# A change to a kernel

A Trainium2 kernel in raw Bass. Each change is traced through the code before it is run; then its result is given, and at the end why.

## The inputs

From the reference program:

~~~python
D_MODEL = 1024
BATCH = 1
SEQ = 512
DEPTH = 1
D_MIX = D_MODEL
A_HEADS = 8
A_HEAD_DIM = 64
A_WIDTH = A_HEADS * A_HEAD_DIM
IDX_HEADS = 8
IDX_DIM = 32
TOPK_MAX = 256
B_HEADS = 8
B_NOPE_DIM = 64
B_ROPE_DIM = 32
B_V_DIM = 64
B_WIDTH = B_HEADS * B_V_DIM
Q_LORA = 256
KV_LORA = 128
ROPE_THETA = 10000.0
Q_BLOCK = 128
DEEPNORM_ALPHA = (2 * DEPTH) ** 0.25
DEEPNORM_BETA = (8 * DEPTH) ** -0.25
LN_EPS = 1e-5
RMS_EPS = 1e-6
IN_SPLITS = (A_WIDTH, A_WIDTH, A_WIDTH, A_WIDTH, IDX_HEADS * IDX_DIM, IDX_DIM, IDX_HEADS,
             Q_LORA, KV_LORA, B_ROPE_DIM, B_WIDTH)
D_IN = sum(IN_SPLITS)
kernel_name = "hymba_dsa_mla_deepnorm_layer"
_drawn_inputs = setup_inputs
def setup_inputs(seed: int = 0) -> dict:
    key = jax.random.key(seed)
    ks = jax.random.split(key, 10)
    x = jax.random.normal(ks[0], (BATCH, SEQ, D_MODEL), jnp.float32)
    positions = jnp.broadcast_to(jnp.arange(SEQ, dtype=jnp.int32), (BATCH, SEQ))
    col_scale = jnp.concatenate([
        jnp.ones((2 * A_WIDTH,), jnp.float32),
        jnp.full((A_WIDTH,), DEEPNORM_BETA, jnp.float32),
        jnp.ones((D_IN - 3 * A_WIDTH,), jnp.float32)])
    w_in = jax.random.normal(ks[1], (DEPTH, D_MODEL, D_IN), jnp.float32) * (D_MODEL ** -0.5) * col_scale
    q_norm_g = 1.0 + 0.01 * jax.random.normal(ks[2], (DEPTH, Q_LORA), jnp.float32)
    w_uq = jax.random.normal(ks[3], (DEPTH, Q_LORA, B_HEADS * (B_NOPE_DIM + B_ROPE_DIM)), jnp.float32) * (Q_LORA ** -0.5)
    kv_norm_g = 1.0 + 0.01 * jax.random.normal(ks[4], (DEPTH, KV_LORA), jnp.float32)
    ukv_scale = jnp.concatenate([jnp.ones((B_NOPE_DIM,), jnp.float32),
                                 jnp.full((B_V_DIM,), DEEPNORM_BETA, jnp.float32)])
    w_ukv = (jax.random.normal(ks[5], (DEPTH, KV_LORA, B_HEADS, B_NOPE_DIM + B_V_DIM), jnp.float32)
             * (KV_LORA ** -0.5) * ukv_scale).reshape(DEPTH, KV_LORA, B_HEADS * (B_NOPE_DIM + B_V_DIM))
    w_out = jax.random.normal(ks[6], (DEPTH, D_MIX, D_MODEL), jnp.float32) * (D_MIX ** -0.5) * DEEPNORM_BETA
    ln_g = 1.0 + 0.01 * jax.random.normal(ks[7], (DEPTH, D_MODEL), jnp.float32)
    ln_b = 0.01 * jax.random.normal(ks[8], (DEPTH, D_MODEL), jnp.float32)
    return {"x": x, "positions": positions, "w_in": w_in, "q_norm_g": q_norm_g,
            "w_uq": w_uq, "kv_norm_g": kv_norm_g, "w_ukv": w_ukv, "w_out": w_out,
            "ln_g": ln_g, "ln_b": ln_b}
def setup_inputs(seed=0):
    import zlib
    import numpy as np
    out = dict(_drawn_inputs(seed))
    spreads = {}
    factors = {'q_norm_g': 8.0, 'w_uq': 3.33, 'kv_norm_g': 8.0, 'ln_g': 5.73, 'ln_b': 5.982}
    for name, (base, spread) in spreads.items():
        noise = np.random.default_rng([zlib.crc32(name.encode()), seed]).standard_normal(out[name].shape)
        drawn = base * np.exp(spread * noise) if base else spread * noise
        out[name] = __import__('jax').numpy.asarray(drawn.astype(out[name].dtype))
    for name, factor in factors.items():
        out[name] = (out[name] * factor).astype(out[name].dtype)
    return out
~~~

## The kernel

This version passes the check below. Parts that the changes do not touch are left out, as marked.

~~~python
import numpy as np
import concourse.bass as bass
from concourse import mybir
from contextlib import ExitStack
P = 128
SEQ, D_MODEL = 512, 1024
TT = SEQ // P
KT = D_MODEL // P
A_HEADS, A_DIM = 8, 64
A_WIDTH = A_HEADS * A_DIM
IDX_HEADS, IDX_DIM = 8, 32
TOP_K = min(256, SEQ // 4)
B_HEADS, NOPE, ROPE_D, V_DIM = 8, 64, 32, 64
B_QK = NOPE + ROPE_D
Q_LORA, KV_LORA = 256, 128
QL_T = Q_LORA // P
ALPHA = 2 ** 0.25
LN_EPS, RMS_EPS = 1e-5, 1e-6
BANK = 512
FREQ_A, FREQ_B = A_DIM // 2, ROPE_D // 2
NFREQ = FREQ_A + FREQ_B
NEG = -3.0e38
TAKEN = -3.3e38
def build(nc, x, xT, positions, freqs, w_in, q_norm_g, w_uq, kv_norm_g, w_ukv, w_out, ln_g, ln_b, out):
    f32, f32r, i32 = mybir.dt.float32, mybir.dt.float32r, mybir.dt.int32
    ACT, ALU = mybir.ActivationFunctionType, mybir.AluOpType
    c0 = 4 * A_WIDTH
    N_IDX = IDX_HEADS * IDX_DIM + IDX_DIM + IDX_HEADS
    N_LAT = Q_LORA + KV_LORA + ROPE_D
    GROUPS = [(c0, N_IDX), (c0 + N_IDX, N_LAT), (0, BANK), (A_WIDTH, BANK), (2 * A_WIDTH, BANK),
              (3 * A_WIDTH, BANK), (c0 + N_IDX + N_LAT, BANK)]
    G_IDX, G_LAT, G_Q, G_K, G_V, G_GA, G_GB = range(7)
    NG = len(GROUPS)
# ... lines 34 to 37 left out
    LOADS = [(w_in_v[:, 2 * q:2 * q + 2, c:c + n], n) for c, n in GROUPS for q in range(KT // 2)]
    C_UQN = 2 * len(LOADS)
    LOADS.append((w_uq_v[:, :, 0:B_HEADS * NOPE], B_HEADS * NOPE))
    C_UQP = 2 * len(LOADS)
    LOADS.append((w_uq_v[:, :, B_HEADS * NOPE:B_HEADS * B_QK], B_HEADS * ROPE_D))
    C_UKN = 2 * len(LOADS)
    C_UKV = C_UKN + 1
    LOADS.append((w_ukv_v, BANK))
    C_OUT = 2 * len(LOADS)
    LOADS += [(w_out_v[:, k], BANK) for k in range(KT)]
    NCHUNK = 2 * len(LOADS)
    RING = 8
    RPAIR = RING // 2
    def width(c):
        return LOADS[c // 2][1]
    ORDER = [3, 2, 1, 0]
    HEADS = A_HEADS
    NU_A = TT * HEADS
    NU = 2 * NU_A
    NPASS = 2 * TT
    def unit(u):
        v, h = divmod(u, HEADS)
        m = ORDER[v % TT]
        return v, m, h, (m + 1) * P
    O_AFTER = [NU_A + HEADS * (i + 1) + OT_AT - T_LAG for i in range(TT - 1)] + [NU]
    slots = []
    for u in range(NU + 1):
        if u < NU:
            slots.append(u)
        for i in range(TT):
            for b in range(2):
                if u == O_AFTER[i] + b * (i < TT - 1):
                    slots.append((i, b))
    OUT_AT = [NU_A + HEADS * (i + 1) + OT_AT + 2 for i in range(TT)]
    slot_of = {x: n for n, x in enumerate(slots)}
    base = -(-nc.sbuf_base // 64) * 64
    def sb(name, kib, shape, dt=f32):
        return nc.alloc_sbuf_tensor_at(name, shape, dt, offset=base + int(kib * 1024))
    x_hi = sb("x_hi", 0, [P, KT, SEQ], f32r)
    x_lo = sb("x_lo", 16, [P, KT, SEQ], f32r)
    qbT = sb("qbT", 0, [B_QK, B_HEADS, SEQ])
    kaT_swap = sb("kaT_swap", 16, [P, A_HEADS, SEQ], f32r)
    wo_lo_a = sb("wo_lo_a", 16, [P, KT // 2, 2, BANK], f32r)
    w_hi = sb("w_hi", 32, [P, RING, BANK], f32r)
    w_lo = sb("w_lo", 48, [P, RING, BANK], f32r)
    wo_hi = sb("wo_hi", 32, [P, KT, 2, BANK], f32r)
    w_raw = sb("w_raw", 64, [P, RING, BANK])
    qpe_tok = sb("qpe_tok", 76, [P, TT, B_HEADS * ROPE_D])
    x_res = sb("x_res", 64, [P, 2, D_MODEL])
    lng = sb("lng", 72, [P, D_MODEL])
    lnb = sb("lnb", 76, [P, D_MODEL])
    iqT = sb("iqT", 80, [P, IDX_HEADS, SEQ - P], f32r)
    ikT = sb("ikT", 92, [P, SEQ], f32r)
    latT_hi = sb("latT_hi", 80, [P, QL_T + 1, SEQ], f32r)
    latT_lo = sb("latT_lo", 86, [P, QL_T + 1, SEQ], f32r)
    oT0 = sb("oT0", 80, [P, 2, KT, P], f32r)
    o_norm = sb("o_norm", 92, [P, A_WIDTH])
    tmp = sb("tmp", 94, [P, 2, BANK])
    y = sb("y", 94, [P, D_MODEL])
    x_raw = sb("x_raw", 98, [P, KT, SEQ])
    iq_st = sb("iq_st", 98, [P, TT - 1, IDX_HEADS, 4, IDX_DIM])
    ik_st = sb("ik_st", 110, [P, TT, 4, IDX_DIM])
    q_st = sb("q_st", 98, [P, TT, A_HEADS, 2, A_DIM])
    kaT = sb("kaT", 98, [P, A_HEADS, SEQ], f32r)
    wo_lo_b = sb("wo_lo_b", 98, [P, KT // 2, 2, BANK], f32r)
    q_tok = sb("q_tok", 114, [P, TT, A_WIDTH])
    k_tok = sb("k_tok", 122, [P, TT, A_WIDTH])
    kbT = sb("kbT", 114, [B_QK, B_HEADS, SEQ])
    relu = sb("relu", 130, [P, 4, BANK])
    q_tmp = sb("q_tmp", 130, [P, 2, BANK])
    vb = sb("vb", 130, [P, TT, B_HEADS * V_DIM])
    idx_tok = sb("idx_tok", 138, [P, TT, N_IDX])
# ... lines 110 to 115 left out
    k_st = sb("k_st", 178, [P, TT, A_HEADS, 2, A_DIM])
    probs = sb("probs", 178, [P, NPROBS, BANK])
    trig_tmp = sb("trig_tmp", 178, [P, 2, 2 * TT * NFREQ])
    probsT = sb("probsT", 188, [P, 3, BANK])
    causal = sb("causal", 194, [P, SEQ])
    score = sb("score", 196, [P, (2 + 3 + 4) * P])
    trig = sb("trig", 200.5, [P, 2, TT, NFREQ])
    ident = sb("ident", 202, [P, P])
    kpe_tok = sb("kpe_tok", 202.5, [P, TT, ROPE_D])
    small = sb("small", 203, [P, 256])
    pos_i = sb("pos_i", 204, [P, TT], i32)
    freq_sb = sb("freq_sb", 204.25, [P, NFREQ])
    def wo_lo(k, half):
        return (wo_lo_a if k < KT // 2 else wo_lo_b)[:, k % (KT // 2), half]
    SCORE_AT = {1: 0, 2: 2 * P, 3: 5 * P}
    at = 0
    def col(n):
        nonlocal at
        at += n
        return small[:, at - n:at]
    pos_f, iw = col(TT), col(TT * IDX_HEADS)
    ssq, lat_r = col(2 * TT), col(2 * TT)
    gq, gkv = col(QL_T), col(1)
    top8 = col(8 * (TT - 1))
    neg_max, row_sum, rinv = col(8), col(NU), col(HEADS)
    stats, aggr, rstd = col(12), col(3), col(1)
    minus_half = col(2 * TT)
    with ExitStack() as ctx:
        ps = ctx.enter_context(nc.psum_tensor("ps", [P, 8, BANK], f32))
        acc, side = ps[:, 0:4], ps[:, 4:8]
        ps_o, ps_y, ps_s, ps_pT = ps[:, 0:2], ps[:, 2:4], ps[:, 4:6], ps[:, 6:8]
        def sem(name):
            return ctx.enter_context(nc.semaphore(name))
        x_loaded = [sem(f"x_loaded{i}") for i in range(5)]
        w_loaded = [sem(f"w_loaded{i}") for i in range(RPAIR)]
        pos_loaded, norm_g_loaded, ln_loaded = sem("pos_loaded"), sem("norm_g_loaded"), sem("ln_loaded")
        xres_loaded = [sem(f"xres_loaded{i}") for i in range(2)]
        kaT_swapped, kpe_copied, stored = sem("kaT_swapped"), sem("kpe_copied"), sem("stored")
        const_ready = sem("const_ready")
        x_hi_ready, x_lo_ready = sem("x_hi_ready"), sem("x_lo_ready")
# ... lines 156 to 173 left out
        scores_ready, masked_ready, probs_ready = sem("scores_ready"), sem("masked_ready"), sem("probs_ready")
        transposed, probsT_copied = sem("transposed"), sem("probsT_copied")
        pv_done = sem("pv_done")
        o_ps_read, o_ready = sem("o_ps_read"), sem("o_ready")
        oT_hi_ready, oT_lo_ready = sem("oT_hi_ready"), sem("oT_lo_ready")
        out_ps_ready, out_ps_read, y_ready = sem("out_ps_ready"), sem("out_ps_read"), sem("y_ready")
# ... lines 180 to 182 left out
        F_IQ, F_IK = 0, 2 * (TT - 1)
        F_LOGIT = F_IK + 1
        F_LAT = F_LOGIT + (TT - 1) * IDX_HEADS
        F_QT = F_LAT + QL_T + 1
        F_KT = F_QT + A_HEADS
        F_END = F_KT + A_HEADS
        A_QPE = NG * TT
        A_QN = A_QPE + TT
        A_KN = A_QN + 4
        A_VB = A_KN + 4
        A_END = A_VB + TT
        A_QPET, A_KPET = A_END + 2, A_END + 6
        def seen(n):
            return 2 * (n // 4)
        def last_seen(fills, bank):
            return seen([n for n in fills if n % 4 == bank][-1]) + 2
        ACC_LAST = [last_seen([*range(A_END), A_QPET, A_QPET + 1, A_KPET], b) for b in range(4)]
        SIDE_LAST = [last_seen(range(F_END), b) for b in range(4)]
        def wait_chunk_used(eng, c):
            g, k = divmod(c, KT)
            if k < KT - 1:
                eng.wait_ge(chunk_used, (KT - 1) * g + k + 1)
            else:
                eng.wait_ge(acc_ready, TT * (g + 1))
        def wait_tok(eng, g, m):
            eng.wait_ge(acc_read[m], 2 * (g + 1))
        def wait_wo_hi(eng, j):
            if j < RING:
                eng.wait_ge(wo_hi_ready, j + 1)
            else:
                eng.wait_ge(w_hi_ready, C_OUT + j - RING + 1)
        @block.sync
        def _(sp):
            def load(q):
                if q >= RPAIR and 2 * q < C_OUT + RING:
                    sp.wait_ge(w_lo_ready, 2 * (q - RPAIR) + 2)
                elif q >= RPAIR:
                    sp.wait_ge(w_lo_ready, C_OUT + q - RPAIR - C_OUT // 2 + 1)
                    sp.wait_ge(wo_lo_ready, q - RPAIR - C_OUT // 2 + 1)
                src, n = LOADS[q]
                s = 2 * (q % RPAIR)
                sp.dma_start(w_raw[:, s:s + 2, 0:n], src).then_inc(w_loaded[q % RPAIR], 16)
            xT_v = xT.rearrange("(k p) t -> p k t", p=P)
            for q, (a, b) in enumerate(((0, 1), (1, 2), (2, 4), (4, 6), (6, 8))):
                sp.dma_start(x_raw[:, a:b, :], xT_v[:, a:b, :]).then_inc(x_loaded[q], 16)
                if q >= 2:
                    load(q - 1)
                if q == 2:
                    sp.dma_start(pos_i[:, :], positions).then_inc(pos_loaded, 16)
                    sp.dma_start(freq_sb[:, :], freqs).then_inc(pos_loaded, 16)
            sp.dma_start(gq, q_norm_g).then_inc(norm_g_loaded, 16)
            sp.dma_start(gkv, kv_norm_g).then_inc(norm_g_loaded, 16)
            for q in range(RPAIR, C_OUT // 2):
                load(q)
            sp.wait_ge(acc_ready, NG * TT)
            for b in range(4):
                sp.wait_ge(side_read[b], SIDE_LAST[b])
            for a in range(2):
                sp.dma_start(kaT_swap[A_DIM * a:A_DIM * (a + 1)].bitcast(f32), kaT[A_DIM * (1 - a):A_DIM * (2 - a)].bitcast(f32)).then_inc(kaT_swapped, 16)
            sp.wait_ge(acc_ready, A_END + 2)
            for q in range(C_OUT // 2, C_OUT // 2 + RPAIR):
                load(q)
            sp.wait_ge(acc_read[2], ACC_LAST[2])
            sp.dma_start(kbT[NOPE:B_QK, 1:B_HEADS, :],
                         kbT[NOPE:B_QK, 0:1, :].broadcast_to([ROPE_D, B_HEADS - 1, SEQ])).then_inc(kpe_copied, 16)
            for q in range(C_OUT // 2 + RPAIR, len(LOADS)):
                load(q)
            sp.wait_ge(w_lo_ready, C_OUT + KT)
            sp.wait_ge(wo_lo_ready, KT)
            sp.dma_start(lng[:, :], ln_g.broadcast_to([P, D_MODEL])).then_inc(ln_loaded, 16)
            sp.dma_start(lnb[:, :], ln_b.broadcast_to([P, D_MODEL])).then_inc(ln_loaded, 16)
            for i in range(2):
                m = ORDER[i]
                sp.dma_start(x_res[:, i, :], x[m * P:(m + 1) * P, :]).then_inc(xres_loaded[i], 16)
            for i, m in enumerate(ORDER):
                for b in range(2):
                    cols = slice(BANK * b, BANK * (b + 1))
                    sp.wait_ge(y_ready, 2 * i + b + 1)
                    sp.dma_start(out[m * P:(m + 1) * P, cols], y[:, cols]).then_inc(stored, 16)
                if i + 2 < TT:
                    m2 = ORDER[i + 2]
                    sp.dma_start(x_res[:, i, :], x[m2 * P:(m2 + 1) * P, :]).then_inc(xres_loaded[i], 16)
            sp.wait_ge(stored, 32 * TT)
        @block.gpsimd
        def _(pool):
            pool.memset(warm[:, :], 0.0).then_inc(warm_ready, 1)
            pool.memset(causal[:, :], 0.0).then_inc(const_ready, 1)
            pool.memset(ident[:, :], 0.0).then_inc(const_ready, 1)
            pool.memset(minus_half, -0.5).then_inc(const_ready, 1)
            pool.wait_ge(const_ready, 3)
            pool.affine_select(out=causal[:, :], in_=causal[:, :], compare_op=ALU.is_ge, fill=NEG,
                               base=SEQ - P, pattern=[[-1, SEQ]], channel_multiplier=1).then_inc(const_ready, 1)
            pool.affine_select(out=ident[:, :], in_=ident[:, :], compare_op=ALU.not_equal, fill=1.0,
                               base=0, pattern=[[-1, P]], channel_multiplier=1).then_inc(const_ready, 1)
            def rotate_queries(m):
                wait_tok(pool, G_Q, m)
                if m == 0:
                    pool.wait_ge(trig_ready, 1)
                    pool.wait_ge(relu_used, (TT - 1) * IDX_HEADS)
                src, t1, t2 = (v.rearrange("p (h a f) -> p h a f", a=2, f=FREQ_A)
                               for v in (q_tok[:, m, :], q_tmp[:, 0, :], q_tmp[:, 1, :]))
                cos, sin = (trig[:, j, m, 0:FREQ_A].unsqueeze(1).broadcast_to([P, A_HEADS, FREQ_A]) for j in (1, 0))
                if m > 0:
                    pool.wait_ge(q_rotated, 2 * m)
                for a in range(2):
                    pool.tensor_tensor(t1[:, :, a], src[:, :, a], cos, ALU.mult).then_inc(q_step, 1)
                    pool.tensor_tensor(t2[:, :, a], src[:, :, 1 - a], sin, ALU.mult).then_inc(q_step, 1)
                pool.wait_ge(q_step, 4 * (m + 1))
                pool.tensor_tensor(src[:, :, 0], t1[:, :, 0], t2[:, :, 0], ALU.subtract).then_inc(q_rotated, 1)
                pool.tensor_tensor(src[:, :, 1], t1[:, :, 1], t2[:, :, 1], ALU.add).then_inc(q_rotated, 1)
            for c in range(C_OUT):
                n, s = width(c), c % RING
                pool.wait_ge(w_loaded[(c // 2) % RPAIR], 16 * (c // 2 // RPAIR + 1))
                pool.wait_ge(w_hi_ready, c + 1)
                pool.tensor_tensor(w_lo[:, s, 0:n], w_raw[:, s, 0:n], w_hi[:, s, 0:n], ALU.subtract).then_inc(w_lo_ready, 1)
                if c == KT * (G_Q + 1) - 1:
                    pool.wait_ge(const_ready, 5)
                    pool.wait_ge(lat_ms_ready, 1)
                    pool.tensor_tensor(lat_r, lat_r, minus_half, ALU.pow).then_inc(lat_rs_ready, 1)
                if c in Q_ROTATE_AT:
                    rotate_queries(Q_ROTATE_AT.index(c))
            for k in range(KT):
                c = C_OUT + 2 * k
                pool.wait_ge(w_loaded[(c // 2) % RPAIR], 16 * (c // 2 // RPAIR + 1))
                wait_wo_hi(pool, c - C_OUT)
                if k == 0:
                    pool.wait_ge(scores_ready, NU_A)
                pool.tensor_tensor(wo_lo(k, 0), w_raw[:, c % RING, :], wo_hi[:, k, 0], ALU.subtract).then_inc(w_lo_ready, 1)
            for i in range(TT):
                pool.wait_ge(var_ready, i + 1)
                pool.tensor_tensor(rstd, aggr[:, 2:3], minus_half[:, 0:1], ALU.pow).then_inc(rstd_ready, 1)
        @block.scalar
        def _(act):
            act.dma_start(w_raw[:, 0:2, 0:N_IDX], LOADS[0][0]).then_inc(w_loaded[0], 16)
            def split_hi(c):
                n, s = width(c), c % RING
                act.wait_ge(w_loaded[(c // 2) % RPAIR], 16 * (c // 2 // RPAIR + 1))
                if c >= C_OUT:
                    k, half = divmod(c - C_OUT, 2)
                    dst = wo_hi[:, k, half]
                else:
                    dst = w_hi[:, s, 0:n]
                    if c >= RING:
                        wait_chunk_used(act, c - RING)
                act.activation(dst, w_raw[:, s, 0:n], ACT.Copy).then_inc(w_hi_ready, 1)
            def evac_group(g):
                dst = {G_IDX: idx_tok, G_LAT: lat_tok, G_Q: q_tok, G_K: k_tok, G_V: va}.get(g, gate)
                off = A_WIDTH if g == G_GB else 0
                n = GROUPS[g][1]
                if g == G_GA:
                    act.wait_ge(relu_used, (TT - 1) * IDX_HEADS)
                    act.wait_ge(kpe_rotated, TT)
                    act.wait_ge(side_ready, F_LAT + QL_T + 1)
                for m in range(TT):
                    act.wait_ge(acc_ready, TT * g + m + 1)
                    act.activation(dst[:, m, off:off + n], acc[:, m, 0:n],
                                   ACT.Silu if g in (G_GA, G_GB) else ACT.Copy).then_inc(acc_read[m], 2)
            for k in range(KT):
                act.wait_ge(x_loaded[k if k < 2 else 1 + k // 2], 16)
                act.activation(x_hi[:, k, :], x_raw[:, k, :], ACT.Copy).then_inc(x_hi_ready, 1)
                split_hi(k)
            def evac_idxT(n):
                act.wait_ge(side_ready, n + 1)
                if n < F_IK:
                    m, quad = divmod(n, 2)
                    dst = iqT[:, 4 * quad:4 * quad + 4, m * P:(m + 1) * P]
                else:
                    dst = ikT[:, :].rearrange("p (a b) -> p a b", a=4)
                act.activation(dst, side[:, n % 4].rearrange("p (a b) -> p a b", a=4), ACT.Copy).then_inc(side_read[n % 4], 2)
            def relu_unit(i):
                n, N = F_LOGIT + i, (2 + i // IDX_HEADS) * P
                act.wait_ge(side_ready, n + 1)
                if i >= 4:
                    act.wait_ge(relu_used, i - 3)
                act.activation(relu[:, i % 4, 0:N], side[:, n % 4, 0:N], ACT.Relu, scale=IDX_DIM ** -0.5).then_inc(side_read[n % 4], 2)
            def evac_lat_hi():
                act.wait_ge(norm_g_loaded, 32)
                for t in range(QL_T + 1):
                    n = F_LAT + t
                    act.wait_ge(side_ready, n + 1)
                    act.activation(latT_hi[:, t, :], side[:, n % 4], ACT.Copy,
                                   scale=gq[:, t:t + 1] if t < QL_T else gkv).then_inc(lat_hi_ready, 1)
            def evac_qT(h):
                n = F_QT + h
                act.wait_ge(side_ready, n + 1)
                act.activation(qaT[:, h, :], side[:, n % 4], ACT.Copy).then_inc(side_read[n % 4], 2)
# ... lines 369 to 404 left out
            for first, dst in ((A_QN, qbT), (A_KN, kbT)):
                for p in range(4):
                    act.wait_ge(acc_ready, first + p + 1)
                    act.activation(dst[0:NOPE, 2 * p, :], acc[0:NOPE, p], ACT.Copy).then_inc(acc_read[p], 1)
            def evac_qpeT(j):
                quad, r = divmod(j, 2)
                act.wait_ge(acc_ready, A_END + quad + 1)
                ins = act.activation(qbT[NOPE:B_QK, 4 * quad + r, :], ps_y[32 * r:32 * r + 32, quad], ACT.Copy)
                if r == 1:
                    ins.then_inc(acc_read[2 + quad], 1)
            def exp_unit(u):
                N = unit(u)[3]
                act.wait_ge(masked_ready, u + 1)
                act.activation(probs[:, u % NPROBS, 0:N], probs[:, u % NPROBS, 0:N], ACT.Exp, bias=neg_max[:, u % 8:u % 8 + 1],
                               scale=-1.0, accum_out=row_sum[:, u:u + 1]).then_inc(probs_ready, 1)
# ... lines 420 to 424 left out
            def copy_probsT(u):
                N = unit(u)[3]
                act.wait_ge(transposed, slot_of[u] + 1)
                if u >= 3:
                    act.wait_ge(pv_done, u - 2)
                act.activation(probsT[:, u % 3, 0:N], ps_pT[:, slot_of[u] % 2, 0:N], ACT.Copy).then_inc(probsT_copied, 1)
            def copy_oT_hi(i, b):
                n = slot_of[i, b]
                if i >= 2 and b == 0:
                    act.wait_ge(out_ps_ready, 2 * (i - 1))
                act.wait_ge(transposed, n + 1)
                act.activation((oT0, oT1)[i % 2][:, 0, 4 * b:4 * b + 4, :],
                               ps_pT[:, n % 2].rearrange("p (a b) -> p a b", a=4), ACT.Copy).then_inc(oT_hi_ready, 1)
            for u in range(NU + T_LAG):
# ... lines 439 to 447 left out
                if u == PET_AT + 7:
                    act.wait_ge(acc_ready, A_END + 3)
                    act.activation(kbT[NOPE:B_QK, 0, :], ps_y[0:ROPE_D, 0], ACT.Copy).then_inc(acc_read[2], 2)
                if 0 <= u - WO_LATE < RING:
                    split_hi(C_OUT + RING + u - WO_LATE)
# ... lines 453 to 455 left out
        def _(dve):
            count = [0]
            def step(ins):
                ins.then_inc(dve_step, 1)
                count[0] += 1
                return count[0]
            def after(ins):
                dve.wait_ge(dve_step, step(ins))
            V = nc.vector
            def x_low(k):
                dve.wait_ge(x_loaded[k if k < 2 else 1 + k // 2], 16)
                dve.wait_ge(x_hi_ready, k + 1)
                V.tensor_tensor(x_lo[:, k, :], x_raw[:, k, :], x_hi[:, k, :], ALU.subtract).then_inc(x_lo_ready, 1)
# ... lines 469 to 472 left out
            ROUND = 1.5 * 2 ** 23
# ... lines 474 to 479 left out
            for half in range(2):
                dst = ang[:, half * nt:(half + 1) * nt].rearrange("p (t f) -> p t f", t=TT)
                last = step(V.tensor_tensor(dst, pos_f.unsqueeze(2).broadcast_to([P, TT, NFREQ]),
                                            freq_sb[:, :].unsqueeze(1).broadcast_to([P, TT, NFREQ]), ALU.mult))
            dve.wait_ge(dve_step, last)
            for half in range(2):
                s = slice(half * nt, (half + 1) * nt)
                last = step(V.tensor_scalar(turns[:, s], ang[:, s], float(1 / two_pi), 0.25 * half, ALU.mult, ALU.add))
            x_low(4)
            dve.wait_ge(dve_step, last)
            after(V.tensor_scalar(turns, turns, ROUND, ROUND, ALU.add, ALU.subtract))
            x_low(5)
# ... lines 492 to 496 left out
            V.tensor_scalar(ang, ang, 3.1415925, -3.1415925, ALU.min, ALU.max).then_inc(trig_arg_ready, 1)
            def rope(dst, src, m, heads, half, f0, wait=None):
                n = heads * 2 * half
                s4 = src.rearrange("p (h a f) -> p h a f", a=2, f=half)
# ... lines 501 to 505 left out
                for a in range(2):
                    step(V.tensor_tensor(t1[:, :, a], s4[:, :, a], cos, ALU.mult))
                    last = step(V.tensor_tensor(t2[:, :, a], s4[:, :, 1 - a], sin, ALU.mult))
                dve.wait_ge(dve_step, last)
                step(V.tensor_tensor(d4[:, :, 0], t1[:, :, 0], t2[:, :, 0], ALU.subtract))
                after(V.tensor_tensor(d4[:, :, 1], t1[:, :, 1], t2[:, :, 1], ALU.add))
# ... lines 512 to 519 left out
            for m in range(TT):
# ... lines 521 to 529 left out
                last = step(V.tensor_copy(kst[:, 0:2].bitcast(f32r), k3))
                dve.wait_ge(dve_step, last)
                if m > 0:
                    for a in (1, 3):
# ... lines 534 to 536 left out
            for m in range(TT):
                wait_tok(dve, G_LAT, m)
                for j, (a, b) in enumerate(((0, Q_LORA), (Q_LORA, Q_LORA + KV_LORA))):
                    src = lat_tok[:, m, a:b]
                    last = step(V.tensor_tensor_reduce(out=tmp[:, m % 2, a:b], in0=src, in1=src, scale=1.0, scalar=0.0,
                                                       op0=ALU.mult, op1=ALU.add, accum_out=ssq[:, 2 * m + j:2 * m + j + 1]))
                dve.wait_ge(dve_step, last)
            ssq2, lat_r2 = (v.rearrange("p (t j) -> p t j", j=2) for v in (ssq, lat_r))
            for j, n in enumerate((Q_LORA, KV_LORA)):
                last = step(V.tensor_scalar(lat_r2[:, :, j], ssq2[:, :, j], 1.0 / n, RMS_EPS, ALU.mult, ALU.add))
            dve.wait_ge(dve_step, last)
            dve.sem_inc(lat_ms_ready, 1)
            dve.wait_ge(lat_rs_ready, 1)
# ... lines 550 to 557 left out
            for i in range((TT - 1) * IDX_HEADS):
                m, h = 1 + i // IDX_HEADS, i % IDX_HEADS
                N = (m + 1) * P
# ... lines 561 to 580 left out
            for t in range(QL_T + 1):
                n = F_LAT + t
                dve.wait_ge(lat_hi_ready, t + 1)
                V.scalar_tensor_tensor(out=latT_lo[:, t, :], in0=side[:, n % 4], scalar=gq[:, t:t + 1] if t < QL_T else gkv,
                                       in1=latT_hi[:, t, :], op0=ALU.mult, op1=ALU.subtract).then_inc(side_read[n % 4], 2)
            def split_parts(dst, src, done):
                d, v = dst, src.rearrange("p (h d) -> p h d", d=A_DIM)
                after(V.tensor_copy(d[:, :, 0].bitcast(f32r), v))
                V.tensor_tensor(d[:, :, 1].bitcast(f32r), v, d[:, :, 0], ALU.subtract).then_inc(done, 1)
# ... lines 590 to 601 left out
            for first, dst in ((A_QN, qbT), (A_KN, kbT)):
                for p in range(4):
                    dve.wait_ge(acc_ready, first + p + 1)
                    V.tensor_copy(dst[0:NOPE, 2 * p + 1, :], acc[NOPE:P, p]).then_inc(acc_read[p], 1)
            def evac_qpeT(j):
                quad, r = divmod(j, 2)
                dve.wait_ge(acc_ready, A_END + quad + 1)
                ins = V.tensor_copy(qbT[NOPE:B_QK, 4 * quad + 2 + r, :], ps_y[64 + 32 * r:96 + 32 * r, quad])
                if r == 1:
                    ins.then_inc(acc_read[2 + quad], 1)
            def mask_unit(u):
# ... lines 613 to 621 left out
                V.tensor_tensor_reduce(out=probs[:, u % NPROBS, 0:N], in0=ps_s[:, u % 2, 0:N], in1=bias, scale=-scale,
                                       scalar=3.0e38, op0=ALU.add, op1=ALU.min,
                                       accum_out=neg_max[:, u % 8:u % 8 + 1]).then_inc(masked_ready, 1)
            def normalise(v):
                dve.wait_ge(pv_done, HEADS * (v + 1))
                after(V.reciprocal(rinv, row_sum[:, HEADS * v:HEADS * (v + 1)]))
                V.tensor_tensor(o_norm[:, :].rearrange("p (h d) -> p h d", h=HEADS),
                                ps_o[:, v % 2].rearrange("p (h d) -> p h d", h=HEADS),
                                rinv.unsqueeze(2).broadcast_to([P, HEADS, A_DIM]), ALU.mult).then_inc(o_ps_read, 1)
            def apply_gate(v):
                m = ORDER[v % TT]
                cols = slice(A_WIDTH * (v // TT), A_WIDTH * (v // TT + 1))
                dve.wait_ge(o_ps_read, v + 1)
                wait_tok(dve, G_GB if v >= TT else G_GA, m)
                V.tensor_tensor(gate[:, m, cols], o_norm[:, :], gate[:, m, cols], ALU.mult).then_inc(o_ready, 1)
            def copy_oT_lo(i, b):
                dst = (oT0, oT1)[i % 2]
                dve.wait_ge(oT_hi_ready, 2 * i + b + 1)
                V.tensor_tensor(dst[:, 1, 4 * b:4 * b + 4, :], ps_pT[:, slot_of[i, b] % 2].rearrange("p (a b) -> p a b", a=4),
                                dst[:, 0, 4 * b:4 * b + 4, :], ALU.subtract).then_inc(oT_lo_ready, 1)
            def wo_high(j):
                c = C_OUT + j
                dve.wait_ge(w_loaded[(c // 2) % RPAIR], 16 * (c // 2 // RPAIR + 1))
                if j == 0:
                    dve.wait_ge(acc_ready, A_END)
                V.tensor_copy(wo_hi[:, j // 2, j % 2], w_raw[:, c % RING, :]).then_inc(wo_hi_ready, 1)
            def wo_low(k):
                c = C_OUT + 2 * k + 1
                dve.wait_ge(w_loaded[(c // 2) % RPAIR], 16 * (c // 2 // RPAIR + 1))
                wait_wo_hi(dve, c - C_OUT)
                if k == 0:
                    dve.wait_ge(scores_ready, NU_A)
                V.tensor_tensor(wo_lo(k, 1), w_raw[:, c % RING, :], wo_hi[:, k, 1], ALU.subtract).then_inc(wo_lo_ready, 1)
            def ln_residual(i, b):
                src = ps_s if i == TT - 1 else ps_y
                cols = slice(BANK * b, BANK * (b + 1))
                if b == 0:
                    dve.wait_ge(xres_loaded[i % 2], 16 * (i // 2 + 1))
                    if i > 0:
                        dve.wait_ge(stored, 32 * i)
                dve.wait_ge(out_ps_ready, 2 * i + b + 1)
                V.scalar_tensor_tensor(out=y[:, cols], in0=x_res[:, i % 2, cols], scalar=ALPHA, in1=src[:, b],
                                       op0=ALU.mult, op1=ALU.add).then_inc(out_ps_read, 1)
                dve.wait_ge(out_ps_read, 2 * i + b + 1)
                step(V.bn_stats(stats[:, 6 * b:6 * b + 6], y[:, cols]))
            def ln_stats(i):
                dve.wait_ge(dve_step, count[0])
                after(V.bn_aggr(aggr[:, 0:2], stats))
                V.tensor_scalar(aggr[:, 2:3], aggr[:, 1:2], LN_EPS, None, ALU.add).then_inc(var_ready, 1)
            def ln_centre(i, b):
                cols = slice(BANK * b, BANK * (b + 1))
                if i == 0 and b == 0:
                    dve.wait_ge(ln_loaded, 32)
                step(V.scalar_tensor_tensor(out=y[:, cols], in0=y[:, cols], scalar=aggr[:, 0:1], in1=lng[:, cols],
                                            op0=ALU.subtract, op1=ALU.mult))
            def ln_scale(i, b):
                cols = slice(BANK * b, BANK * (b + 1))
                dve.wait_ge(dve_step, count[0])
                dve.wait_ge(rstd_ready, i + 1)
                V.scalar_tensor_tensor(out=y[:, cols], in0=y[:, cols], scalar=rstd, in1=lnb[:, cols],
                                       op0=ALU.mult, op1=ALU.add).then_inc(y_ready, 1)
            def ln_schedule(t):
                u = OUT_AT[t]
                return [(u + 5, lambda: ln_residual(t, 0)), (u + 8, lambda: ln_residual(t, 1)), (u + 9, lambda: ln_stats(t)),
                        (u + 9, lambda: ln_centre(t, 0)), (u + 10, lambda: ln_centre(t, 1)),
                        (u + 10, lambda: ln_scale(t, 0)), (u + 11, lambda: ln_scale(t, 1))]
            for u in range(NU):
                mask_unit(u)
                v, j = divmod(u, HEADS)
                i = v - TT
                if v > 0 and j == PV_LAG:
                    normalise(v - 1)
                if v > 0 and j == (PV_LAG + 1 if v <= TT else PV_LAG):
                    apply_gate(v - 1)
                if 0 < u <= TT:
# ... lines 697 to 701 left out
                if 0 <= u - WO_EARLY < RING:
                    wo_high(u - WO_EARLY)
                if 0 <= u - NU_A < 4:
                    wo_low(u - NU_A)
                if 0 <= u - WO_LATE - 3 < RING and (u - WO_LATE - 3) % 2 == 0:
                    wo_low(4 + (u - WO_LATE - 3) // 2)
                if 0 < i and OT_AT <= j < OT_AT + 2:
                    copy_oT_lo(i - 1, j - OT_AT)
                for t in range(TT - 2):
                    for at_u, take in ln_schedule(t):
                        if at_u == u:
                            take()
            normalise(NPASS - 1)
            apply_gate(NPASS - 1)
            for b in range(2):
                copy_oT_lo(TT - 1, b)
            for t in range(TT):
                for at_u, take in ln_schedule(t):
                    if at_u >= NU or t >= TT - 2:
                        take()
        @block.tensor
        def _(pe):
            mm = nc.tensor.matmul
            def products(dst, pairs, start, stop):
                for j, (a, b) in enumerate(pairs):
                    ins = mm(dst, a, b, start=start and j == 0, stop=stop and j == len(pairs) - 1)
                return ins
            def group(g, beside=None):
                n = GROUPS[g][1]
                for k in range(KT):
                    c = KT * g + k
                    s = c % RING
# ... lines 734 to 761 left out
            def fill(n):
                if n >= 4:
                    pe.wait_ge(side_read[n % 4], seen(n))
                return side[:, n % 4]
# ... lines 766 to 778 left out
            def idx_logits(i):
                m, h = 1 + i // IDX_HEADS, i % IDX_HEADS
                N = (m + 1) * P
                bank = fill(F_LOGIT + i)
                if i == 0:
                    for n in range(F_IK - 3, F_IK + 1):
                        pe.wait_ge(side_read[n % 4], seen(n) + 2)
                mm(bank[:, 0:N], iqT[:, h, (m - 1) * P:m * P], ikT[:, 0:N], start=True, stop=True).then_inc(side_ready, 1)
            def lat_transposes():
                pe.wait_ge(lat_normed, 2 * TT)
                for t in range(QL_T + 1):
                    bank = fill(F_LAT + t)
                    for m in range(TT):
                        ins = nc.tensor.transpose(bank[:, m * P:(m + 1) * P], lat_tok[:, m, t * P:(t + 1) * P], ident[:, :])
                    ins.then_inc(side_ready, 1)
            def a_transposes(first, src, h):
                bank = fill(first + h)
                for m in range(TT):
                    if h == 0:
                        pe.wait_ge(q_split if first == F_QT else k_split, m + 1)
                    ins = nc.tensor.transpose(bank[:, m * P:(m + 1) * P], src[:, m, h].rearrange("p a d -> p (a d)"), ident[:, :])
                ins.then_inc(side_ready, 1)
# ... lines 801 to 824 left out
            def wait_chunk(c):
                pe.wait_ge(w_hi_ready, c + 1)
                pe.wait_ge(w_lo_ready, c + 1)
# ... lines 828 to 847 left out
            for p in range(4):
                pe.wait_ge(acc_read[p], seen(A_KN + p))
                s, cols = C_UKN % RING, slice(p * P, (p + 1) * P)
                products(acc[:, p], ((w_hi[:, s, cols], latT_hi[:, QL_T, :]), (w_hi[:, s, cols], latT_lo[:, QL_T, :]),
                                     (w_lo[:, s, cols], latT_hi[:, QL_T, :])), True, True).then_inc(acc_ready, 1)
            def qpe_transposes():
                pe.wait_ge(qpe_rotated, TT)
                for quad in range(2):
                    pe.wait_ge(acc_read[2 + quad], seen(A_QPET + quad))
                    for m in range(TT):
                        ins = nc.tensor.transpose(ps_y[:, quad, m * P:(m + 1) * P], qpe_tok[:, m, quad * P:(quad + 1) * P], ident[:, :])
                    ins.then_inc(acc_ready, 1)
            def kpe_transposes():
                pe.wait_ge(kpe_rotated, TT)
                pe.wait_ge(acc_read[2], seen(A_KPET))
                for m in range(TT):
                    ins = nc.tensor.transpose(ps_y[0:ROPE_D, 0, m * P:(m + 1) * P], kpe_tok[:, m, :], ident[:, :])
                ins.then_inc(acc_ready, 1)
            def scores(u):
# ... lines 867 to 870 left out
                else:
                    pe.wait_ge(masked_ready, u - 1)
                t = slice(m * P, (m + 1) * P)
                if v < TT:
# ... lines 875 to 895 left out
            def slot(n):
                if n < 2:
                    pe.wait_ge(side_read[2 + n], SIDE_LAST[2 + n])
                elif isinstance(slots[n - 2], int):
                    pe.wait_ge(probsT_copied, slots[n - 2] + 1)
                else:
                    i, b = slots[n - 2]
                    pe.wait_ge(oT_lo_ready, 2 * i + b + 1)
                return ps_pT[:, n % 2]
            def transposes(u):
                v, m, h, N = unit(u)
                bank = slot(slot_of[u])
                pe.wait_ge(probs_ready, u + 1)
                for j in range(m + 1):
                    ins = nc.tensor.transpose(bank[:, j * P:(j + 1) * P], probs[:, u % NPROBS, j * P:(j + 1) * P], ident[:, :])
                ins.then_inc(transposed, 1)
            def outputs(u):
                v, m, h, N = unit(u)
                if h == 0:
                    if v < 2:
                        pe.wait_ge(acc_read[v], ACC_LAST[v])
                    else:
                        pe.wait_ge(o_ps_read, v - 1)
                    if v == 0:
                        for t in range(TT):
# ... lines 921 to 923 left out
                for j in range(m + 1):
                    ins = mm(ps_o[:, v % 2, h * A_DIM:(h + 1) * A_DIM], probsT[:, u % 3, j * P:(j + 1) * P],
                             vals[:, j, h * A_DIM:(h + 1) * A_DIM], start=(j == 0), stop=(j == m))
                ins.then_inc(pv_done, 1)
            def o_transposes(i, b):
                m = ORDER[i]
                bank = slot(slot_of[i, b])
                pe.wait_ge(o_ready, TT + i + 1)
                for j in range(4):
                    ins = nc.tensor.transpose(bank[:, j * P:(j + 1) * P], gate[:, m, (4 * b + j) * P:(4 * b + j + 1) * P], ident[:, :])
                ins.then_inc(transposed, 1)
            def out_products(i, a, z):
                last = i == TT - 1
                for n in range(a, z):
                    b, r = divmod(n, 3 * KT)
                    k, j = divmod(r, 3)
                    if b == 0 and j == 0 and k in (0, KT // 2):
                        pe.wait_ge(oT_hi_ready, 2 * i + 1 + (k > 0))
                        pe.wait_ge(oT_lo_ready, 2 * i + 1 + (k > 0))
                    if n == 0:
                        if i == 0:
                            pe.wait_ge(w_lo_ready, C_OUT + KT)
                            pe.wait_ge(wo_lo_ready, KT)
                    if r == 0:
                        if last:
                            pe.wait_ge(masked_ready, NU)
                        elif i == 0:
                            pe.wait_ge(acc_read[2 + b], ACC_LAST[2 + b])
                        else:
                            pe.wait_ge(out_ps_read, 2 * i - 1 + b)
                    o, w = ((0, wo_hi[:, k, b]), (0, wo_lo(k, b)), (1, wo_hi[:, k, b]))[j]
                    ins = mm((ps_s if last else ps_y)[:, b], oT[i % 2][:, o, k, :], w, start=(r == 0), stop=(r == 3 * KT - 1))
                    if r == 3 * KT - 1:
                        ins.then_inc(out_ps_ready, 1)
            oT = (oT0, oT1)
            NSTEP = 6 * KT
            per = NSTEP // HEADS
            for u in range(NU + PV_LAG):
                if 2 <= u < NU:
                    scores(u)
                if 0 <= u - T_LAG < NU:
                    transposes(u - T_LAG)
                if u - PV_LAG >= 0:
                    outputs(u - PV_LAG)
# ... lines 968 to 970 left out
                    kpe_transposes()
                i, j = divmod(u - NU_A, HEADS)
                if 0 < i < TT and OT_AT <= j < OT_AT + 2:
                    o_transposes(i - 1, j - OT_AT)
                for t in range(TT - 1):
                    if 0 <= u - OUT_AT[t] < HEADS:
                        out_products(t, per * (u - OUT_AT[t]), per * (u - OUT_AT[t] + 1))
            done = per * (NU + PV_LAG - OUT_AT[TT - 2])
            out_products(TT - 2, done, NSTEP - LAST_STEPS)
            for b in range(2):
                o_transposes(TT - 1, b)
            out_products(TT - 2, NSTEP - LAST_STEPS, NSTEP)
            out_products(TT - 1, 0, NSTEP)
LAST_STEPS = 6
NWARM = 12
T_LAG, PV_LAG = 3, 4
NPROBS = 5
OT_AT = 5
QT_AT, KT_AT = 4, 4
PET_AT = 8
WO_EARLY, WO_LATE = 14, 36
Q_ROTATE_AT = [28, 33, 38, 43]
def kernel(**inputs):
    import concourse.bacc as bacc
    from concourse.bass_utils import run_bass_kernel_spmd
# ... lines 996 to 999 left out
    def parts(w, n):
        return np.concatenate([w[:, :, :n].reshape(w.shape[0], -1), w[:, :, n:].reshape(w.shape[0], -1)], axis=1)
    freqs = np.concatenate([np.float32(10000.0) ** (-np.arange(0, d, 2, dtype=np.float32) / np.float32(d))
                            for d in (A_DIM, ROPE_D)]).astype(np.float32)
    arrays = {
# ... lines 1005 to 1007 left out
        "freqs": np.tile(freqs, (P, 1)),
# ... lines 1009 to 1018 left out
    aps = {n: nc.dram_tensor(f"in_{n}", v.shape, mybir.dt.from_np(v.dtype), kind="ExternalInput").ap()
           for n, v in arrays.items()}
    out = nc.dram_tensor("out_y", (SEQ, D_MODEL), mybir.dt.float32, kind="ExternalOutput").ap()
# ... lines 1022 to 1025 left out
~~~

## The check

Each version is built for the chip and then run in the instruction-level simulator with its race detector on. The run must end, and the outputs must be finite and agree with the reference within bounds. A version can fail by a data race, a semaphore race, a deadlock, NaN or inf, wrong values, a read of memory that it has not written, or a refusal by the build. The simulator fills memory that was never written with NaN and refuses most reads of bytes that still belong to an earlier tile. The race detector takes semaphore waits and drains, with what follows from them, as order. Queue order serves between TensorE's matmuls and transposes, except in the row-tile case below; on another engine it does not order a compute instruction's write after an earlier compute instruction's read, whatever the distance. It also counts as data races, when nothing orders them, two engines on one PSUM bank and 32-partition quadrant, reads included; two matmuls from different row tiles of one tiling mode into one bank and quadrant; and two Pool instructions in which different Q7 cores both read or both write the same 16 partitions, the cores being counted from each operand's start partition. A wait on an engine's compute instruction covers its earlier compute instructions. Most reads of SBUF or PSUM bytes last written under another tensor's name are refused, padding included.

## Change 1, to the kernel above

~~~diff
--- before.py
+++ after.py
@@ -69,6 +69,8 @@
                 if u == O_AFTER[i] + b * (i < TT - 1):
                     slots.append((i, b))
     OUT_AT = [NU_A + HEADS * (i + 1) + OT_AT + 2 for i in range(TT)]
+    PIECES = [[slice(0, BANK), slice(BANK, D_MODEL)]] * (TT - 1) + [[slice(0, BANK), slice(BANK, BANK + BANK // 2),
+                                                                    slice(BANK + BANK // 2, D_MODEL)]]
     slot_of = {x: n for n, x in enumerate(slots)}
     base = -(-nc.sbuf_base // 64) * 64
     def sb(name, kib, shape, dt=f32):
@@ -94,6 +96,7 @@
     o_norm = sb("o_norm", 92, [P, A_WIDTH])
     tmp = sb("tmp", 94, [P, 2, BANK])
     y = sb("y", 94, [P, D_MODEL])
+    y_last = sb("y_last", 0, [P, D_MODEL])
     x_raw = sb("x_raw", 98, [P, KT, SEQ])
     iq_st = sb("iq_st", 98, [P, TT - 1, IDX_HEADS, 4, IDX_DIM])
     ik_st = sb("ik_st", 110, [P, TT, 4, IDX_DIM])
@@ -127,6 +130,8 @@
     freq_sb = sb("freq_sb", 204.25, [P, NFREQ])
     def wo_lo(k, half):
         return (wo_lo_a if k < KT // 2 else wo_lo_b)[:, k % (KT // 2), half]
+    def y_of(i):
+        return y_last if i == TT - 1 else y
     SCORE_AT = {1: 0, 2: 2 * P, 3: 5 * P}
     at = 0
     def col(n):
@@ -138,7 +143,7 @@
     gq, gkv = col(QL_T), col(1)
     top8 = col(8 * (TT - 1))
     neg_max, row_sum, rinv = col(8), col(NU), col(HEADS)
-    stats, aggr, rstd = col(12), col(3), col(1)
+    stats, aggr, rstd = col(24), col(3), col(1)
     minus_half = col(2 * TT)
     with ExitStack() as ctx:
         ps = ctx.enter_context(nc.psum_tensor("ps", [P, 8, BANK], f32))
@@ -255,14 +260,13 @@
                 m = ORDER[i]
                 sp.dma_start(x_res[:, i, :], x[m * P:(m + 1) * P, :]).then_inc(xres_loaded[i], 16)
             for i, m in enumerate(ORDER):
-                for b in range(2):
-                    cols = slice(BANK * b, BANK * (b + 1))
+                for b, cols in enumerate(PIECES[i]):
                     sp.wait_ge(y_ready, 2 * i + b + 1)
-                    sp.dma_start(out[m * P:(m + 1) * P, cols], y[:, cols]).then_inc(stored, 16)
+                    sp.dma_start(out[m * P:(m + 1) * P, cols], y_of(i)[:, cols]).then_inc(stored, 16)
                 if i + 2 < TT:
                     m2 = ORDER[i + 2]
                     sp.dma_start(x_res[:, i, :], x[m2 * P:(m2 + 1) * P, :]).then_inc(xres_loaded[i], 16)
-            sp.wait_ge(stored, 32 * TT)
+            sp.wait_ge(stored, 16 * sum(len(pieces) for pieces in PIECES))
         @block.gpsimd
         def _(pool):
             pool.memset(warm[:, :], 0.0).then_inc(warm_ready, 1)
@@ -653,32 +657,34 @@
                     dve.wait_ge(scores_ready, NU_A)
                 V.tensor_tensor(wo_lo(k, 1), w_raw[:, c % RING, :], wo_hi[:, k, 1], ALU.subtract).then_inc(wo_lo_ready, 1)
             def ln_residual(i, b):
-                src = ps_s if i == TT - 1 else ps_y
-                cols = slice(BANK * b, BANK * (b + 1))
+                cols, v = PIECES[i][b], y_of(i)
+                src = (ps_s if i == TT - 1 else ps_y)[:, :, :].rearrange("p a b -> p (a b)")
                 if b == 0:
                     dve.wait_ge(xres_loaded[i % 2], 16 * (i // 2 + 1))
-                    if i > 0:
+                    if 0 < i < TT - 1:
                         dve.wait_ge(stored, 32 * i)
                 dve.wait_ge(out_ps_ready, 2 * i + b + 1)
-                V.scalar_tensor_tensor(out=y[:, cols], in0=x_res[:, i % 2, cols], scalar=ALPHA, in1=src[:, b],
+                V.scalar_tensor_tensor(out=v[:, cols], in0=x_res[:, i % 2, cols], scalar=ALPHA, in1=src[:, cols],
                                        op0=ALU.mult, op1=ALU.add).then_inc(out_ps_read, 1)
                 dve.wait_ge(out_ps_read, 2 * i + b + 1)
-                step(V.bn_stats(stats[:, 6 * b:6 * b + 6], y[:, cols]))
+                n = BANK if i < TT - 1 else BANK // 2
+                for a in range(cols.start // n, cols.stop // n):
+                    step(V.bn_stats(stats[:, 6 * a:6 * a + 6], v[:, a * n:(a + 1) * n]))
             def ln_stats(i):
                 dve.wait_ge(dve_step, count[0])
-                after(V.bn_aggr(aggr[:, 0:2], stats))
+                after(V.bn_aggr(aggr[:, 0:2], stats[:, 0:12 if i < TT - 1 else 24]))
                 V.tensor_scalar(aggr[:, 2:3], aggr[:, 1:2], LN_EPS, None, ALU.add).then_inc(var_ready, 1)
             def ln_centre(i, b):
-                cols = slice(BANK * b, BANK * (b + 1))
+                cols, v = PIECES[i][b], y_of(i)
                 if i == 0 and b == 0:
                     dve.wait_ge(ln_loaded, 32)
-                step(V.scalar_tensor_tensor(out=y[:, cols], in0=y[:, cols], scalar=aggr[:, 0:1], in1=lng[:, cols],
+                step(V.scalar_tensor_tensor(out=v[:, cols], in0=v[:, cols], scalar=aggr[:, 0:1], in1=lng[:, cols],
                                             op0=ALU.subtract, op1=ALU.mult))
             def ln_scale(i, b):
-                cols = slice(BANK * b, BANK * (b + 1))
+                cols, v = PIECES[i][b], y_of(i)
                 dve.wait_ge(dve_step, count[0])
                 dve.wait_ge(rstd_ready, i + 1)
-                V.scalar_tensor_tensor(out=y[:, cols], in0=y[:, cols], scalar=rstd, in1=lnb[:, cols],
+                V.scalar_tensor_tensor(out=v[:, cols], in0=v[:, cols], scalar=rstd, in1=lnb[:, cols],
                                        op0=ALU.mult, op1=ALU.add).then_inc(y_ready, 1)
             def ln_schedule(t):
                 u = OUT_AT[t]
@@ -711,14 +717,22 @@
                     for at_u, take in ln_schedule(t):
                         if at_u == u:
                             take()
+            for at_u, take in ln_schedule(TT - 3):
+                if at_u >= NU:
+                    take()
             normalise(NPASS - 1)
             apply_gate(NPASS - 1)
             for b in range(2):
                 copy_oT_lo(TT - 1, b)
-            for t in range(TT):
-                for at_u, take in ln_schedule(t):
-                    if at_u >= NU or t >= TT - 2:
-                        take()
+            for t in range(TT - 2, TT):
+                pieces = range(len(PIECES[t]))
+                for b in pieces:
+                    ln_residual(t, b)
+                ln_stats(t)
+                for b in pieces:
+                    ln_centre(t, b)
+                for b in pieces:
+                    ln_scale(t, b)
         @block.tensor
         def _(pe):
             mm = nc.tensor.matmul
@@ -934,9 +948,12 @@
                 ins.then_inc(transposed, 1)
             def out_products(i, a, z):
                 last = i == TT - 1
+                dst = (ps_s if last else ps_y)[:, :, :].rearrange("p a b -> p (a b)")
                 for n in range(a, z):
                     b, r = divmod(n, 3 * KT)
                     k, j = divmod(r, 3)
+                    cols = PIECES[i][b]
+                    half, wcols = cols.start // BANK, slice(cols.start % BANK, cols.start % BANK + cols.stop - cols.start)
                     if b == 0 and j == 0 and k in (0, KT // 2):
                         pe.wait_ge(oT_hi_ready, 2 * i + 1 + (k > 0))
                         pe.wait_ge(oT_lo_ready, 2 * i + 1 + (k > 0))
@@ -951,8 +968,8 @@
                             pe.wait_ge(acc_read[2 + b], ACC_LAST[2 + b])
                         else:
                             pe.wait_ge(out_ps_read, 2 * i - 1 + b)
-                    o, w = ((0, wo_hi[:, k, b]), (0, wo_lo(k, b)), (1, wo_hi[:, k, b]))[j]
-                    ins = mm((ps_s if last else ps_y)[:, b], oT[i % 2][:, o, k, :], w, start=(r == 0), stop=(r == 3 * KT - 1))
+                    o, w = ((0, wo_hi[:, k, half]), (0, wo_lo(k, half)), (1, wo_hi[:, k, half]))[j]
+                    ins = mm(dst[:, cols], oT[i % 2][:, o, k, :], w[:, wcols], start=(r == 0), stop=(r == 3 * KT - 1))
                     if r == 3 * KT - 1:
                         ins.then_inc(out_ps_ready, 1)
             oT = (oT0, oT1)
@@ -980,7 +997,7 @@
             for b in range(2):
                 o_transposes(TT - 1, b)
             out_products(TT - 2, NSTEP - LAST_STEPS, NSTEP)
-            out_products(TT - 1, 0, NSTEP)
+            out_products(TT - 1, 0, 3 * KT * len(PIECES[TT - 1]))
 LAST_STEPS = 6
 NWARM = 12
 T_LAG, PV_LAG = 3, 4
~~~

### Trace

1. The diff, hunk by hunk.
   - `PIECES`: two 512-column slices for tiles 0 to 2; three slices (0:512, 512:768, 768:1024) for tile 3.
   - `y_last`: a new SBUF tensor at 0 KiB, 4 KiB per partition, over `x_hi` and `qbT`.
   - `y_of(i)`: selects `y_last` for tile 3.
   - `stats`: 12 columns become 24 inside `small`.
   - Sync queue: stores go by piece, from `y_of(i)`. The final wait on `stored` is recomputed.
   - `ln_residual`, `ln_stats`, `ln_centre`, `ln_scale`: pieces, a flattened PSUM source, half-size `bn_stats` for tile 3, and no `stored` wait for tile 3.
   - DVE tail: the rest of tile 1's schedule moves before `normalise(NPASS - 1)`. Tiles 2 and 3 are written as plain loops.
   - `out_products`: flattened destination, `half` and `wcols`. The last call runs to 72 steps.

2. Space in `small`. The columns are 4 + 32 (`pos_f`, `iw`), 8 + 8, 2 + 1, 24, 8 + 64 + 8, 24 + 3 + 1, and 8. That totals 195 of 256, so `minus_half` still fits.

3. Is `y_last` safe over `qbT`? It covers heads 0 and 1 of `qbT`, with `x_hi` beneath. The last PE reads of `qbT` are in `scores(u)` up to u = 63. The first write of `y_last` is `ln_residual(3, 0)`, after `dve.wait_ge(out_ps_ready, 7)`. The matmul that raises it to 7 is issued after every `scores`, and a wait on it covers the earlier TensorE instructions. The writers of `qbT` fed those scores. The bytes the store reads are written first under the name `y_last`. Closed by the `out_ps_ready` wait.

4. Is dropping the `stored` wait for tile 3 sound? `if 0 < i < TT - 1` keeps 32 for tile 1 and 64 for tile 2. Tile 3 writes another buffer, so the stores of `y` need not have landed. Can tile 3's increments meet an earlier wait? DVE passes 64 before tile 2's `y_ready`, so no later store has been issued by then. The final wait is 16 * 9 = 144, matching 2 + 2 + 2 + 3 stores.

5. Counts on `y_ready`. Tiles 0 to 2 make 6 increments and tile 3 makes 7, 8 and 9. Sync waits for 2*3 + b + 1, the same values. `out_ps_read` also reaches 7, 8 and 9, as DVE waits. `x_res` slot 1 is reloaded for tile 3 once `y_ready` is 4, and `xres_loaded[1]` is awaited at 32.

6. Statistics. Tile 3 has n = 256. Piece 0 gives a = 0, 1; piece 1 gives a = 2; piece 2 gives a = 3. The columns written are 0:24, and `bn_aggr` reads 0:24. Does tile 3's write to `stats` follow tile 2's read? That `bn_aggr` is inside `after(...)`, which waits for it. `aggr` and `rstd` are guarded by the `dve_step`, `var_ready` and `rstd_ready` waits as the calls come in the same order.

7. The moved tail. OUT_AT = 47, 55, 63, 71. Tile 1's entries are at 60, 63, 64, 64, 65, 65, 66, so its two residuals run in the loop, and stats, centre and scale come after it. They need only `rstd_ready` 2, which Pool gives after `var_ready` 2. No PE progress is needed, so moving them before `normalise(7)` makes no cycle. `normalise(7)` writes `o_norm` after the read by `apply_gate(6)`; the `after` on the reciprocal covers that read.

8. PE at the end. The loop does 30 steps of tile 2, then 30 to 42, then the transposes, then 42 to 48, then `out_products(3, 0, 72)`. For tile 3, n = 0..23 is b = 0 with half 0 and wcols 0:512. n = 24..47 is b = 1 with half 1 and wcols 0:256. n = 48..71 is b = 2 with half 1 and wcols 256:512. Each output stays within one bank: piece 0 in ps bank 4, pieces 1 and 2 both in ps bank 5. The shapes are legal: a 128 x 128 stationary operand and a 256-column moving one.

9. Does `start=True` on piece 2 spoil piece 1? Both are in bank 5, and the Trainium skill's PSUM page states that `first_mm` clears the bits of the whole bank, not the data. Piece 1's group has stopped by n = 47, so its sums remain. The values are intact.

10. Who touches bank 5 while piece 2 is accumulating? At n = 47, `ins.then_inc(out_ps_ready, 1)` raises it to 8. DVE then passes `dve.wait_ge(out_ps_ready, 2 * i + b + 1)` with value 8 and reads `in1=src[:, cols]`, columns 512:768 of `ps_s`, bank 5, all four quadrants. PE goes on to n = 48, where r == 0 and `last` is true. The only wait is `pe.wait_ge(masked_ready, NU)`, already met at 64. The wait on `out_ps_read` is in the `else` branch, which tile 3 never takes.
    - From n = 48 to 71 PE writes columns 768:1024 of bank 5, again in all four quadrants.
    - Other waits at n = 48: the `oT` waits require b == 0, and the weight waits require n == 0. None applies.
    - On the DVE side, the read of piece 1 waits for 8, not 9. It is therefore ordered after piece 1 only, not after piece 2.

11. Could disjoint columns excuse it? The Trainium skill's PSUM page says a collision is by bank and quadrant: a TensorE write against a VectorE read of disjoint columns still raises `PSUM_COLLISION`. The check counts the same pair as a data race. In the old form piece 1 was the whole bank and nothing followed it, so this pair is new.

12. Piece 0 against pieces 1 and 2: DVE reads bank 4 while PE writes bank 5, which is clean. Tiles 0 to 2 keep their old bank division and their `out_ps_read` waits. `scalar_tensor_tensor` has one PSUM input and an SBUF output, which is legal.

13. Weighing. Space, counts, reuse of `qbT`'s bytes, statistics and the moved tail all close. One fault stands: the read by `ln_residual(3, 1)` and the matmuls n = 48..71 share bank 5 with no semaphore path either way. It lacks order on every schedule, and the numbers themselves would likely be right. The forecast is a data race reported on that PSUM bank.

Verdict before the run: it fails with a data race (chance of passing: 4 in 100).

### Result

The version failed with a data race.

~~~text
PsumBankConflict: PSUM bank conflict (core 0): DVE READ(ps) and the earlier PE WRITE(ps) both use PSUM bank 5, partitions 0-31, and nothing orders them: the earlier instruction is PE instruction #1555 and engine DVE is only synchronized with PE instructions through #1536.
Prior Instruction I-4370 :  PE Matmult out=[dt.float32@ps_set+2816:[[4096, 128], [1, 256]]] in=[dt.float32r@wo_hi_56_set+6912:[[8192, 128], [1, 256]], dt.float32r@oT1_89_set+768:[[2048, 128], [1, 128]]] start_tensor_calc=False stop_tensor_calc=False tile_size=(128, 128) tile_position=(0, 0) 
Current Instruction I-2220 : DVE TensorScalarPtr wait:S[out_ps_ready]>=8 out=[dt.float32@y_last_70_set+512:[[1024, 128], [1, 256]]] in=[dt.float32@x_res_59_set+1536:[[2048, 128], [1, 256]], 1.189207115002721, dt.float32@ps_set+2560:[[4096, 128], [1, 256]]] op0=AluOpType.mult reverse0=False op1=AluOpType.add reverse1=False apply_transpose=False is_tensor_scalar_addr=False is_scalar_tensor_tensor=True is_tensor_tensor_scan=False negate_second_output=False  update:S[out_ps_read]++1
~~~

## Trying a fix

Step 10 found this: DVE I-2220 is the read by `ln_residual(3, 1)` after `out_ps_ready` >= 8; PE I-4370 belongs to piece 2, also in bank 5. Piece 2 needs a bank free of readers; bank 0 provides one without making PE wait for DVE.

~~~diff
--- before.py
+++ after.py
@@ -133,4 +133,8 @@
     def y_of(i):
         return y_last if i == TT - 1 else y
+    def out_bank(i, b):
+        cols = PIECES[i][b]
+        dst = ps_o[:, 0] if b == 2 else (ps_s if i == TT - 1 else ps_y)[:, b]
+        return dst[:, 0:cols.stop - cols.start]
     SCORE_AT = {1: 0, 2: 2 * P, 3: 5 * P}
     at = 0
@@ -659,5 +663,5 @@
             def ln_residual(i, b):
                 cols, v = PIECES[i][b], y_of(i)
-                src = (ps_s if i == TT - 1 else ps_y)[:, :, :].rearrange("p a b -> p (a b)")
+                src = out_bank(i, b)
                 if b == 0:
                     dve.wait_ge(xres_loaded[i % 2], 16 * (i // 2 + 1))
@@ -665,5 +669,5 @@
                         dve.wait_ge(stored, 32 * i)
                 dve.wait_ge(out_ps_ready, 2 * i + b + 1)
-                V.scalar_tensor_tensor(out=v[:, cols], in0=x_res[:, i % 2, cols], scalar=ALPHA, in1=src[:, cols],
+                V.scalar_tensor_tensor(out=v[:, cols], in0=x_res[:, i % 2, cols], scalar=ALPHA, in1=src,
                                        op0=ALU.mult, op1=ALU.add).then_inc(out_ps_read, 1)
                 dve.wait_ge(out_ps_read, 2 * i + b + 1)
@@ -949,5 +953,4 @@
             def out_products(i, a, z):
                 last = i == TT - 1
-                dst = (ps_s if last else ps_y)[:, :, :].rearrange("p a b -> p (a b)")
                 for n in range(a, z):
                     b, r = divmod(n, 3 * KT)
@@ -970,5 +973,5 @@
                             pe.wait_ge(out_ps_read, 2 * i - 1 + b)
                     o, w = ((0, wo_hi[:, k, half]), (0, wo_lo(k, half)), (1, wo_hi[:, k, half]))[j]
-                    ins = mm(dst[:, cols], oT[i % 2][:, o, k, :], w[:, wcols], start=(r == 0), stop=(r == 3 * KT - 1))
+                    ins = mm(out_bank(i, b), oT[i % 2][:, o, k, :], w[:, wcols], start=(r == 0), stop=(r == 3 * KT - 1))
                     if r == 3 * KT - 1:
                         ins.then_inc(out_ps_ready, 1)
~~~

Tile 3's pieces now use banks 4, 5 and 0, so no DVE read meets the next piece's matmuls. Bank 0 was last read by `normalise(6)`; PE's wait for `o_ready` 8 before the last transposes covers that read. No semaphore count or tensor size changes, and PE and DVE share `out_bank`. The remaining risk is an unseen fault in `y_last` or the 24-column statistics; the trace closes both. Chance of passing: 91 in 100.

The patched version passed the check.

The run confirms that giving piece 2 bank 0 removes the conflict and that no other fault shows in the check; the patched version was not run on a chip. The patch cures the fault and adds no wait: PE can still work on piece 2 while DVE reads piece 1. It gives up only the placement of piece 2 in bank 5. No run tested the moved tail or the new statistics alone.

## Why change 1 failed

The rule is the one from the Trainium skill's PSUM page that step 11 uses: two engines are kept apart by bank and 32-partition quadrant, not by column. Before the change, tile 3's second piece filled bank 5 and no matmul wrote there after its ready signal. A chip would be harmed too: that page reports mostly wrong data for a colliding read. This kernel on a chip: not run.

The trace in hindsight. Step 10 decided it, naming the exact read and the matmuls n = 48..71; step 11 supplied the bank rule. One false step: step 13 says "the numbers themselves would likely be right". The sums in PSUM are sound, as step 9 shows, but the PSUM page says a colliding read mostly returns wrong data on trn2, so that fails where the accesses overlap.

The other counts recompute: 195 columns, 144 for `stored`, OUT_AT 47, 55, 63, 71, and 30, 42, 48, 72 steps. Step 3 rests partly on `scores`, which is partly left out. The patched version passes with `y_last`, `stats`, the store counts and the moved tail unchanged, which settles those doubts for the check only.

To carry over. When a change splits one PSUM bank's output into pieces with separate ready signals, check that the reader of an early piece is ordered against the matmuls of the later piece in that bank and quadrant; disjoint columns do not help. Either order the read and the later piece's matmuls by a wait, or give the later piece another bank, and make sure that its first matmul is ordered after that bank's last reader, by a new wait or by one already passed.
